# Hybrid attention and pooling block with gated feed-forward, prompt and samples

A Trainium2 kernel in Tile, and a series of changes to it. Each change is traced through the code, then its result is given.

The kernel normalises 1024 prompt tokens and 8 sample tokens, turns them feature-major into `hTh`/`hTl`, and forms k, v, q, pool and gate projections, with each fp32 operand split into a high and a low `F32R` part. Sixteen attention units (block, kv head) run as scores, transpose and values one step apart, and the closures in `fill` put projection matmuls between them as `FILLS` prescribes. Gated attention and pool products are then summed into `Mh`/`Ml`, projected, added to the residual and passed through a gated SiLU feed-forward in four groups. TensorE accumulates in PSUM banks, VectorE and ScalarE evacuate them and, with GpSimd, transform the tiles, and SyncE issues most of the DMAs. The 1032-column tiles come from the pools u1 (28 slots), u2 (7), kp (3), t0p (2) and bcp (1); the tracked tile accesses order the engines, and `defer`/`tick` only move work to a later place in the trace.

## The inputs

The reference program's inputs, by name, type and shape:

~~~text
x_prompt: float32 [1, 1024, 1024]
x_sample: float32 [8, 1, 1024]
cache_k: float32 [1, 8, 128, 2, 64]
cache_v: float32 [1, 8, 128, 2, 64]
state_pool: float32 [1, 8, 15, 512]
norm1: float32 [1, 1024]
w_in: float32 [1, 1024, 3328]
q_norm: float32 [1, 64]
k_norm: float32 [1, 64]
sinks: float32 [1, 8]
pool_mix_w: float32 [1, 4, 128, 128]
pool_scale: float32 [1, 512]
w_pool_proj: float32 [1, 512, 1024]
w_attn_proj: float32 [1, 512, 1024]
w_out: float32 [1, 1024, 1024]
norm2: float32 [1, 1024]
w_gate: float32 [1, 1024, 2816]
w_up: float32 [1, 1024, 2816]
w_down: float32 [1, 2816, 1024]
~~~

## The kernel

This version passes the check below.

~~~python
from contextlib import ExitStack
import concourse.bass as bass
import concourse.tile as tile
from concourse import mybir
from concourse.masks import make_identity
F32 = mybir.dt.float32
F32R = mybir.dt.float32r
I32 = mybir.dt.int32
AF = mybir.ActivationFunctionType
ALU = mybir.AluOpType
AX = mybir.AxisListType
PSUM = bass.MemoryType.PSUM
DRAM = bass.MemoryType.DRAM
P = 128
NS = 8
SEQ = 1024
NT = NS + SEQ
KD = 8
D_FF = 2816
NF = D_FF // P
NEG = -1e30
EPS = 1e-6
CH = ((0, 264), (264, 384), (648, 384))
CB = ((0, 1), (2, 3, 4), (5, 6, 7))
_TC = dict(schedule_with_timeline_sim=True)
FILLS = (2, 2, 2, 1, 1, 1, 1, 1, 1, 1, 1, 1, 1, 1, 1, 2, 3, 8)
NFG = sum(FILLS) - 18
ORDER = (("g", 4), ("e", 0), ("g", 5), ("e", 1), ("g", 6), ("e", 2), ("b", 0), ("b", 1), ("e", 3), ("b", 2), ("b", 3),
         ("b", 4), ("b", 5), ("g", 7), ("b", 6), ("b", 7))
HALF = ((slice(0, 64), slice(64, 128)), (slice(64, 128), slice(0, 64)))
GROUPS = ((0, 6), (6, 12), (12, 18), (18, 22))
def hybrid_step(tc, x_prompt, x_sample, cache_k, cache_v, state_pool, norm1, w_in, q_norm, k_norm, sinks,
                pool_mix_w, pool_scale, w_pool_proj, w_attn_proj, w_out, norm2, w_gate, w_up, w_down,
                y_prompt, y_sample, new_k_prompt, new_v_prompt, new_pool_prompt,
                new_k_sample, new_v_sample, new_pool_sample):
    nc = tc.nc
    V, A, G, T, SP = nc.vector, nc.scalar, nc.gpsimd, nc.tensor, nc.sync
    def pool(name, bufs=1, side="left", **kw):
        es = ExitStack()
        p = es.enter_context(tc.tile_pool(name=name, bufs=bufs, side=side, reuse_waits="tile", **kw))
        return p, es
    def psum_pool(name, bufs):
        es = ExitStack()
        p = es.enter_context(tc.tile_pool(name=name, bufs=bufs, space=PSUM, reuse_waits="tile"))
        return p, es
    const, const_es = pool("const")
    wp, wp_es = pool("wp")
    tmp, tmp_es = pool("tmp", bufs=4)
    scr, scr_es = pool("scr", space=DRAM)
    def t512(name):
        return tmp.tile([P, 512], F32, tag="t512", name=name)
    warm = const.tile([P, 1], F32, name="warm")
    V.memset(warm, 1.0)
    A.activation(warm, warm, AF.Square)
    ident = const.tile([P, P], F32, name="ident")
    make_identity(nc, ident)
    ones = const.tile([P, P], F32, name="ones")
    G.memset(ones, 1.0)
    bones = const.tile([P, P], F32, name="bones")
    G.memset(bones, 0.0)
    G.memset(bones[0:64, 0:64], 1.0)
    G.memset(bones[64:128, 64:128], 1.0)
    mask = const.tile([P, 384], F32, name="mask")
    G.memset(mask, 0.0)
    G.affine_select(out=mask, in_=mask, pattern=[[1, 384]], base=0, channel_multiplier=-1,
                    compare_op=ALU.is_ge, fill=NEG)
    G.affine_select(out=mask, in_=mask, pattern=[[-1, 384]], base=128, channel_multiplier=1,
                    compare_op=ALU.is_ge, fill=NEG)
    icnt = const.tile([P, 16], F32, name="icnt")
    for i in range(16):
        G.memset(icnt[:, i:i + 1], 1.0 / (i + 1))
    bm64 = const.tile([64, 8], F32, name="bm64")
    G.memset(bm64, 1.0)
    G.affine_select(out=bm64, in_=bm64, pattern=[[-8, 8]], base=0, channel_multiplier=1,
                    compare_op=ALU.is_ge, fill=0.0)
    G.affine_select(out=bm64, in_=bm64, pattern=[[8, 8]], base=7, channel_multiplier=-1,
                    compare_op=ALU.is_ge, fill=0.0)
    sinkb = const.tile([P, 8], F32, name="sinkb")
    knb = const.tile([P, 64], F32, name="knb")
    sink64 = const.tile([64, 1], F32, name="sink64")
    def late_vectors():
        SP.dma_start(sinkb, sinks.broadcast_to([P, 8]))
        SP.dma_start(knb, k_norm.broadcast_to([P, 64]))
        for b in range(8):
            SP.dma_start(sink64[8 * b:8 * b + 8, :], sinks.rearrange("o h -> h o"))
    cols = const.tile([P, 22], F32, name="cols")
    g1 = [cols[:, k:k + 1] for k in range(8)]
    g2 = [cols[:, 8 + k:9 + k] for k in range(8)]
    psc = [cols[:, 16 + g:17 + g] for g in range(4)]
    knc = cols[:, 21:22]
    qn8 = const.tile([P, 1], F32, name="qn8")
    rq = const.tile([P, 8, 2, 4], F32, name="rq")
    ssq = const.tile([P, 8, 2, 4], F32, name="ssq")
    qks = const.tile([P, 5, NS], F32, name="qks")
    vst = const.tile([NS, P], F32, name="vst")
    def rsqrt(y, v, n, parts, e):
        a = const.tile([P, 40], F32, tag="rs_a", bufs=2, name="rs_a")[:parts, :n]
        e.tensor_scalar(y.bitcast(I32), v.bitcast(I32), -0.5, 1597463007.0, op0=ALU.mult, op1=ALU.add)
        for _ in range(3):
            e.tensor_mul(a, y, y)
            if e is V:
                V.scalar_tensor_tensor(a, a, -0.5, v, ALU.mult, ALU.mult)
                V.scalar_tensor_tensor(y, a, 1.5, y, ALU.add, ALU.mult)
            else:
                e.tensor_mul(a, a, v)
                e.tensor_scalar(a, a, -0.5, 1.5, op0=ALU.mult, op1=ALU.add)
                e.tensor_mul(y, y, a)
    def rstd_of(ss, n, inv, name, parts=P, e=G):
        v = const.tile([P, 40], F32, tag="rs_v", bufs=2, name="rs_v")[:parts, :n]
        y = const.tile([P, 40], F32, tag="rs_y", bufs=3, name=name)[:parts, :n]
        V.tensor_scalar(v, ss, inv, EPS, op0=ALU.mult, op1=ALU.add)
        rsqrt(y, v, n, parts, e)
        return y
    def wsplit(raw, nk, e=V, p=None, bufs=4):
        hi = (p or wp).tile([P, 4, P], F32R, tag="whi", bufs=bufs, name="whi")[:, :nk]
        lo = (p or wp).tile([P, 4, P], F32R, tag="wlo", bufs=bufs, name="wlo")[:, :nk]
        A.copy(hi, raw)
        e.tensor_sub(lo, raw, hi.bitcast(F32))
        return hi, lo
    def wraw(nk=4):
        return wp.tile([P, 4, P], F32, tag="wraw", bufs=3, name="wraw")[:, :nk]
    def wload(view, k0, k1, c0, e=V):
        us = []
        for k in range(k0, k1, 4):
            n = min(4, k1 - k)
            raw = wraw(n)
            SP.dma_start(raw, view[:, k:k + n, c0:c0 + P])
            us.append((n,) + wsplit(raw, n, e))
        return [(hi[:, i], lo[:, i]) for n, hi, lo in us for i in range(n)]
    def wload_q(j, e=V, p=None, bufs=4):
        us = []
        for k in range(0, 8, 4):
            raw = wraw()
            for half in range(2):
                c0 = 512 + 64 * (j + 4 * half)
                SP.dma_start(raw[:, :, 64 * half:64 * half + 64], win_v[:, k:k + 4, c0:c0 + 64])
            us.append(wsplit(raw, 4, e, p, bufs))
        return [(hi[:, i], lo[:, i]) for hi, lo in us for i in range(4)]
    def wload_attn(c0):
        raw = wraw()
        for half in range(2):
            SP.dma_start(raw[64 * half:64 * half + 64], wap_v[half][:, :, c0:c0 + P])
        hi, lo = wsplit(raw, 4)
        return [(hi[:, i], lo[:, i]) for i in range(4)]
    def mm(ps, ws, rhs):
        n = len(ws)
        for k, (wh, wl) in enumerate(ws):
            xh, xl = rhs(k)
            T.matmul(ps, lhsT=wh, rhs=xh, start=(k == 0), stop=False)
            T.matmul(ps, lhsT=wh, rhs=xl, start=False, stop=False)
            T.matmul(ps, lhsT=wl, rhs=xh, start=False, stop=(k == n - 1))
    def split(hi, lo, src, e=V):
        A.copy(hi, src)
        e.tensor_sub(lo, src, hi.bitcast(F32))
    win_v = w_in[0].rearrange("(k p) c -> p k c", p=P)
    wpp_v = w_pool_proj[0].rearrange("(k p) c -> p k c", p=P)
    wap_v = [w_attn_proj[0][256 * s:256 * s + 256].rearrange("(j p) c -> p j c", p=64) for s in range(2)]
    wo_v = w_out[0].rearrange("(k p) c -> p k c", p=P)
    wg_v = w_gate[0].rearrange("(k p) c -> p k c", p=P)
    wu_v = w_up[0].rearrange("(k p) c -> p k c", p=P)
    wd_v = w_down[0].rearrange("(f p) c -> p f c", p=P)
    xscr = scr.tile([P, KD, NT], F32, name="xscr")
    def shift_caches():
        G.dma_start(new_k_sample[0][:, 0:127], cache_k[0][:, 1:128])
        G.dma_start(new_v_sample[0][:, 0:127], cache_v[0][:, 1:128])
        G.dma_start(new_pool_sample[0][:, 0:14], state_pool[0][:, 1:15])
    pend = []
    def defer(fn, n=1):
        pend.append([n, fn])
    def tick():
        for e in list(pend):
            e[0] -= 1
            if e[0] <= 0:
                pend.remove(e)
                e[1]()
    def flush():
        while pend:
            tick()
    u1, u1_es = pool("u1", bufs=28)
    def unit(p, name, dt=F32):
        return p.tile([P, NT], dt, tag="u", name=name)
    ps1, ps1_es = psum_pool("ps1", 8)
    def bank(name):
        return ps1.tile([P, 512], F32, tag="ps", name=name)
    hTh = [unit(u1, f"hTh{k}", F32R) for k in range(KD)]
    hTl = [unit(u1, f"hTl{k}", F32R) for k in range(KD)]
    QA, QB = [], []
    bcp, bcp_es = pool("bcp", side="right")
    bc1 = unit(bcp, "bc1")
    t0p, t0p_es = pool("t0p", bufs=2, side="right")
    kp, kp_es = pool("kp", bufs=3, side="right")
    kvp, kvp_es = pool("kv", side="right")
    Kh = [unit(kp, f"Kh{kv}", F32R) for kv in range(2)]
    Kl = unit(kp, "Kl", F32R)
    VV = kvp.tile([P, 8, 4, 64], F32R, name="VV")
    st, st_es = pool("st", side="right")
    def vectors(r0, r1):
        rows = t512("rows")
        srcs = [(norm1, 0, 8), (norm2, 8, 8), (pool_scale, 16, 4)]
        for src, r, n in srcs:
            if r0 <= r < r1:
                SP.dma_start(rows[r - r0:r - r0 + n, :P], src.rearrange("o (r c) -> (o r) c", c=P))
        for half in range(2):
            for src, r in ((q_norm, 20), (k_norm, 21)):
                if r0 <= r < r1:
                    SP.dma_start(rows[r - r0:r - r0 + 1, half * 64:half * 64 + 64], src)
        pc = bank("pc")
        T.transpose(pc[:, :r1 - r0], rows[:r1 - r0, :P], ident[:r1 - r0, :r1 - r0])
        V.tensor_copy(cols[:, r0:r1], pc[:, :r1 - r0])
    def vectors2():
        vectors(8, 22)
        V.tensor_scalar(qn8, cols[:, 20:21], 0.125, None, op0=ALU.mult)
    def norm_load(c):
        tiles = []
        if c == 0:
            xt = st.tile([NS, 1024], F32, name="xs")
            SP.dma_start(xt, x_sample[:, 0])
            tiles.append((NS, 0, xt))
        for i, b in enumerate(CB[c]):
            xt = unit(u1, "xr")
            for q in range(2):
                SP.dma_start(xt[:, 512 * q:512 * q + 512], x_prompt[0, b * P:(b + 1) * P, 512 * q:512 * q + 512])
            tiles.append((P, (NS if c == 0 else 0) + P * i, xt))
        return tiles
    def norm_stats(c, tiles):
        nt = len(tiles)
        ss = const.tile([P, 4], F32, tag="ss", bufs=2, name="ss")
        if c == 0:
            V.memset(ss, 1.0)
        for i, (n, off, xt) in enumerate(tiles):
            junk = unit(u1, "junk")
            if i % 2:
                A.activation(junk[:n, :1024], xt[:n, :1024], AF.Square, accum_out=ss[:n, i:i + 1])
            else:
                V.tensor_tensor_reduce(junk[:n, :1024], xt[:n, :1024], xt[:n, :1024], op0=ALU.mult, op1=ALU.add,
                                       scale=1.0, scalar=0.0, accum_out=ss[:n, i:i + 1])
        return rstd_of(ss[:, :nt], nt, 1.0 / 1024, "rstd1")
    def norm_turn(c, tiles):
        c0, N = CH[c]
        for k in range(KD):
            pt = bank("pt")
            for n, off, xt in tiles:
                T.transpose(pt[:, off:off + n], xt[:n, k * P:(k + 1) * P], ident[:n, :n])
            hi, lo = hTh[k][:, c0:c0 + N], hTl[k][:, c0:c0 + N]
            A.activation(hi, pt[:, :N], AF.Copy, scale=g1[k])
            V.scalar_tensor_tensor(lo, pt[:, :N], g1[k], hi.bitcast(F32), ALU.mult, ALU.subtract)
            xT = st.tile([P, 384], F32, tag="xT", bufs=8, name="xT")[:, :N]
            A.copy(xT, pt[:, :N])
            SP.dma_start(xscr[:, k, c0:c0 + N], xT)
    def norm_bc(c, tiles, rstd):
        c0, N = CH[c]
        pb = bank("pb")
        for i, (n, off, xt) in enumerate(tiles):
            dg = t512("dg")
            V.tensor_scalar(dg[:n, :n], ident[:n, :n], rstd[:n, i:i + 1], None, op0=ALU.mult)
            T.matmul(pb[:, off:off + n], lhsT=ones[:n, :], rhs=dg[:n, :n], start=True, stop=True)
        A.copy(bc1[:, c0:c0 + N], pb[:, :N])
    def bc_of(c):
        return bc1[:, CH[c][0]:CH[c][0] + CH[c][1]]
    def rhs_of(hi, lo, c):
        c0, N = CH[c]
        return lambda k: (hi[k][:, c0:c0 + N], lo[k][:, c0:c0 + N])
    def group(ws, hi, lo, c, ps):
        ps = ps[:, :CH[c][1]]
        mm(ps, ws, rhs_of(hi, lo, c))
        return ps
    def do_k(ws, c):
        N, nb, o = CH[c][1], len(CB[c]), (NS if c == 0 else 0)
        b0 = CB[c][0]
        ps = group(ws, hTh, hTl, c, bank("pk"))
        def rest():
            kr = t512("kr")[:, :N]
            V.tensor_mul(kr, ps, bc_of(c))
            if c == 0:
                V.tensor_copy(qks[:, 4], kr[:, :NS])
            def token_major():
                pt = bank("pkt")[:, :nb * P]
                for i in range(nb):
                    T.transpose(pt[:, i * P:(i + 1) * P], kr[:, o + i * P:o + (i + 1) * P], ident)
                sq = t512("ksq")[:, :nb * P]
                A.activation(sq, pt, AF.Square)
                ss = const.tile([P, 8], F32, tag="kss", bufs=2, name="kss")[:, :2 * nb]
                V.reduce_sum(ss, sq.rearrange("p (g d) -> p g d", d=64), axis=AX.X)
                rstd = rstd_of(ss, 2 * nb, 1.0 / 64, "rstdk")
                kt = t512("kt")[:, :nb * P]
                V.tensor_mul(kt.rearrange("p (g d) -> p g d", d=64), pt.rearrange("p (g d) -> p g d", d=64),
                             rstd.unsqueeze(2).broadcast_to([P, 2 * nb, 64]))
                if CB[c][-1] == 7:
                    nk = t512("nk")[:, :P]
                    V.tensor_mul(nk.rearrange("p (g d) -> p g d", d=64),
                                 kt[:, (nb - 1) * P:nb * P].rearrange("p (g d) -> p g d", d=64),
                                 knb.unsqueeze(1).broadcast_to([P, 2, 64]))
                    SP.dma_start(new_k_prompt[0, 0].rearrange("t h d -> t (h d)"), nk)
                def back():
                    pt2 = bank("pk2")[:, :nb * P]
                    for i in range(nb):
                        T.transpose(pt2[:, i * P:(i + 1) * P], kt[:, i * P:(i + 1) * P], ident)
                    sl = slice(b0 * P, (b0 + nb) * P)
                    for kv, (d, e) in enumerate(HALF):
                        A.activation(Kh[kv][d, sl], pt2[d], AF.Copy, scale=knc[d])
                        V.scalar_tensor_tensor(Kl[d, sl], pt2[d], knc[d], Kh[kv][d, sl].bitcast(F32),
                                               ALU.mult, ALU.subtract)
                        G.tensor_copy(Kh[kv][e, sl], Kh[kv][d, sl])
                defer(back, 3)
            tick()
            defer(token_major)
        return rest
    def do_v(ws, c):
        N, nb, o = CH[c][1], len(CB[c]), (NS if c == 0 else 0)
        b0 = CB[c][0]
        ps = group(ws, hTh, hTl, c, bank("pv"))
        def rest():
            vr = t512("vr")[:, :N]
            V.tensor_mul(vr, ps, bc_of(c))
            def token_major():
                pt = bank("pvt")
                for i in range(nb):
                    T.transpose(pt[:, i * P:(i + 1) * P], vr[:, o + i * P:o + (i + 1) * P], ident)
                if c == 0:
                    T.transpose(pt[:NS, 384:512], vr[:, :NS], ident)
                vb = VV[:, b0:b0 + nb]
                split(vb[:, :, 0:4:3], vb[:, :, 1:3], pt[:, :nb * P].rearrange("p (b g d) -> p b g d", g=2, d=64))
                if c == 0:
                    V.tensor_copy(vst, pt[:NS, 384:512])
                    SP.dma_start(new_v_sample[0, :, 127].rearrange("b h d -> b (h d)"), vst)
                if CB[c][-1] == 7:
                    nv = t512("nv")[:, :P]
                    V.tensor_copy(nv, pt[:, (nb - 1) * P:nb * P])
                    SP.dma_start(new_v_prompt[0, 0].rearrange("t h d -> t (h d)"), nv)
            tick()
            defer(token_major)
        return rest
    def do_q(ws, c, j, bank, last=False):
        c0, N = CH[c]
        nb, o, b0 = len(CB[c]), (NS if c == 0 else 0), CB[c][0]
        if c == 0:
            QA.append(unit(u1, f"QA{j}", F32R))
            QB.append(unit(u1, f"QB{j}", F32R))
        ps = group(ws, hTh, hTl, c, bank("pq"))
        def rest():
            qr = t512("qr")[:, :N]
            V.tensor_mul(qr, ps, bc_of(c))
            qa, qb = QA[j][:, c0:c0 + N], QB[j][:, c0:c0 + N]
            for q, (d, e) in zip((qa, qb), HALF):
                A.activation(q[d], qr[d], AF.Copy, scale=qn8[d])
            sq = t512("qsq")[:, :N]
            A.activation(sq, qr, AF.Square)
            for q, (d, e) in zip((qa, qb), HALF):
                V.scalar_tensor_tensor(q[e], qr[d], qn8[d], q[d].bitcast(F32), ALU.mult, ALU.subtract)
            if c == 0:
                V.tensor_copy(qks[:, j], qr[:, :NS])
            def stats():
                pt = bank("pqt")[:, :nb * P]
                for i in range(nb):
                    T.transpose(pt[:, i * P:(i + 1) * P], sq[:, o + i * P:o + (i + 1) * P], ident)
                V.reduce_sum(ssq[:, b0:b0 + nb, :, j], pt.rearrange("p (b g d) -> p b g d", g=2, d=64), axis=AX.X)
                if last:
                    r = rstd_of(ssq[:, b0:b0 + nb].rearrange("p b g j -> p (b g j)"), nb * 8, 1.0 / 64, "rstdq")
                    V.tensor_copy(rq[:, b0:b0 + nb].rearrange("p b g j -> p (b g j)"), r)
            tick()
            defer(stats)
        return rest
    vectors(0, 8)
    tl = [norm_load(0)]
    wk = wload(win_v, 0, 8, 1024, G)
    wv = wload(win_v, 0, 8, 1152, G)
    wq = wload_q(0, G, st, 2)
    tl.append(norm_load(1))
    norm_turn(0, tl[0])
    after = [do_k(wk, 0)]
    rs = [norm_stats(0, tl[0])]
    after.append(do_v(wv, 0))
    norm_turn(1, tl[1])
    after.append(do_q(wq, 0, 0, bank))
    vectors2()
    tl.append(norm_load(2))
    norm_bc(0, tl[0], rs[0])
    rs.append(norm_stats(1, tl[1]))
    rk = do_k(wk, 1)
    for f in after:
        f()
    norm_turn(2, tl[2])
    rv = do_v(wv, 1)
    norm_bc(1, tl[1], rs[1])
    rk()
    rv()
    late_vectors()
    do_q(wq, 1, 0, bank)()
    rs.append(norm_stats(2, tl[2]))
    rk = do_k(wk, 2)
    rv = do_v(wv, 2)
    norm_bc(2, tl[2], rs[2])
    rk()
    rv()
    do_q(wq, 2, 0, bank)()
    wqs = {}
    for j in (1, 2):
        wqs[j] = wload_q(j)
        do_q(wqs[j], 0, j, bank)()
    flush()
    st_es.close()
    ps1_es.close()
    at, at_es = pool("at", bufs=2, side="right")
    ps2, ps2_es = psum_pool("ps2", 1)
    u = [unit(u1, f"uu{g}") for g in range(4)]
    def ptile(tag, name):
        return ps2.tile([P, 512], F32, tag=tag, bufs=2, name=name)
    tm = [unit(t0p, f"t{m}") for m in range(2)]
    class Att:
        pass
    def att_scores(b, kv):
        q0 = NS + P * b
        d = HALF[kv][0]
        k0 = P * max(b - 1, 0)
        mk = mask[:, 0:256] if b else mask[:, 128:384]
        a = Att()
        a.pr = pr = at.tile([P, 4, 256], F32, tag="p", bufs=3, name="pr")
        mx = at.tile([P, 4], F32, tag="mx", bufs=3, name="mx")
        nm = at.tile([P, 4], F32, tag="nm", bufs=3, name="nm")
        dn = at.tile([P, 4], F32, tag="dn", bufs=3, name="dn")
        es = at.tile([P, 4], F32, tag="es", bufs=3, name="es")
        q_all = (QA, QB)[kv]
        kh = Kh[kv][:, k0:k0 + 256]
        kl = Kl[d, k0:k0 + 256]
        for jp in range(2):
            s = ptile("s", "s")
            for jj in range(2):
                j = 2 * jp + jj
                sv = s[:, 256 * jj:256 * jj + 256]
                T.matmul(sv, lhsT=q_all[j][:, q0:q0 + P], rhs=kh, start=True, stop=False)
                T.matmul(sv, lhsT=q_all[j][d, q0:q0 + P], rhs=kl, start=False, stop=True)
            for jj in range(2):
                j = 2 * jp + jj
                V.tensor_tensor_reduce(pr[:, j], s[:, 256 * jj:256 * jj + 256], mk, op0=ALU.add, op1=ALU.max,
                                       scale=rq[:, b, kv, j:j + 1], scalar=sinkb[:, 4 * kv + j:4 * kv + j + 1],
                                       accum_out=mx[:, j:j + 1])
        V.tensor_scalar(nm, mx, -1.0, None, op0=ALU.mult)
        V.tensor_sub(es, sinkb[:, 4 * kv:4 * kv + 4], mx)
        for j in range(4):
            A.activation(pr[:, j], pr[:, j], AF.Exp, bias=nm[:, j:j + 1], accum_out=dn[:, j:j + 1])
        A.activation(es, es, AF.Exp)
        V.tensor_add(dn, dn, es)
        V.reciprocal(dn, dn)
        for j in range(4):
            if j == 0:
                a.ins = G.tensor_scalar(pr[:, j], pr[:, j], dn[:, j:j + 1], None, op0=ALU.mult)
            elif j == 3:
                A.activation(pr[:, j], pr[:, j], AF.Copy, scale=dn[:, j:j + 1])
            else:
                V.tensor_scalar(pr[:, j], pr[:, j], dn[:, j:j + 1], None, op0=ALU.mult)
        return a
    def att_transpose(b, kv, a):
        a.ph, a.pl = {}, {}
        for hf in range(min(b + 1, 2)):
            pt = ptile("t", "pt")
            for j in range(4):
                T.transpose(pt[:, P * j:P * j + P], a.pr[:, j, P * hf:P * hf + P], ident)
            a.ph[hf] = at.tile([P, 512], F32R, tag="ph", bufs=3, name="ph")
            a.pl[hf] = at.tile([P, 512], F32R, tag="pl", bufs=3, name="pl")
            split(a.ph[hf], a.pl[hf], pt)
    yt = [None]
    def att_values(b, kv, a):
        q0 = NS + P * b
        d, e = HALF[kv]
        if kv == 0:
            yt[0] = t512("yt")
        y = yt[0]
        py = ptile("y", "py")
        n = min(b + 1, 2)
        for hf in range(n):
            vv = VV[:, max(b - 1, 0) + hf, 2 * kv:2 * kv + 2].rearrange("p g d -> p (g d)")
            T.matmul(py, lhsT=vv, rhs=a.ph[hf], start=(hf == 0), stop=False)
            T.matmul(py, lhsT=vv, rhs=a.pl[hf], start=False, stop=(hf == n - 1))
        A.copy(y[d], py[e])
        V.tensor_add(y[d], py[d], y[d])
        if kv == 1:
            for j in range(4):
                a.ya = A.copy(QA[j][:, q0:q0 + P], y[:, P * j:P * j + P])
            for j in range(4):
                a.yv = V.tensor_sub(QB[j][:, q0:q0 + P], y[:, P * j:P * j + P], QA[j][:, q0:q0 + P].bitcast(F32))
    sums = const.tile([P, 4, 8], F32, name="sums")
    def pool_state():
        sm = t512("sps")
        SP.dma_start(sm[:120], state_pool[0].rearrange("b t c -> (b t) c"))
        pt = ptile("t", "pts")
        for g in range(4):
            T.transpose(pt[:, 120 * g:120 * g + 120], sm[:120, P * g:P * g + P], ident[:120, :120])
        stT = pt[:, 0:480].rearrange("p (g b t) -> p g b t", g=4, b=8)
        for g in range(4):
            V.reduce_sum(sums[:, g], stT[:, g, :, 16 - (2 << g):15], axis=AX.X)
    def u_group(g, c):
        c0, N = CH[c]
        if c == 0:
            wu_[0] = wload(win_v, 0, 8, P * g)
        ps = group(wu_[0], hTh, hTl, c, ptile("mm", "pu"))
        V.tensor_mul(u[g][:, c0:c0 + N], ps, bc_of(c))
        tick()
    wu_ = [None]
    def pool_means(g):
        w = 2 << g
        ug = u[g]
        po = bank3("po")
        T.transpose(po[:15, 0:P], ug[:, NT - 15:NT], ident)
        T.transpose(po[:NS, P:2 * P], ug[:, 0:NS], ident)
        ob = t512("ob")
        V.tensor_copy(ob[:15, 0:P], po[:15, 0:P])
        V.tensor_copy(ob[:NS, P:2 * P], po[:NS, P:2 * P])
        SP.dma_start(new_pool_prompt[0, 0, :, P * g:P * g + P], ob[:15, 0:P])
        SP.dma_start(new_pool_sample[0, :, 14, P * g:P * g + P], ob[:NS, P:2 * P])
        V.tensor_add(sums[:, g], sums[:, g], ug[:, 0:NS])
        src = ug[:, NS:NT]
        sw = [unit(u2 if g < 3 else u1, "sw")[:, :SEQ] for _ in range(min(2, g + 1))]
        for i in range(g + 1):
            d = 1 << i
            dst = sw[i % 2]
            V.tensor_add(dst[:, d:], src[:, d:], src[:, :SEQ - d])
            V.tensor_copy(dst[:, :d], src[:, :d])
            src = dst
        out = ug[:, NS:NT]
        hd = const.tile([P, 16], F32, tag="hd", bufs=2, name="hd")[:, :w]
        V.tensor_mul(hd, src[:, :w], icnt[:, :w])
        V.tensor_sub(hd, hd, out[:, :w])
        V.scalar_tensor_tensor(out, src, 1.0 / w, out, ALU.mult, ALU.subtract)
        V.tensor_copy(out[:, :w], hd)
        V.scalar_tensor_tensor(ug[:, 0:NS], sums[:, g], 1.0 / w, ug[:, 0:NS], ALU.mult, ALU.subtract)
        Eh.append(unit(u2 if g < 3 else u1, "Eh", F32R))
        El.append(unit(u2 if g < 3 else u1, "El", F32R))
        for c0, N in CH:
            split(Eh[g][:, c0:c0 + N], El[g][:, c0:c0 + N], ug[:, c0:c0 + N])
    def sample_attention():
        sm = at.tile([P, 40], F32, tag="sm", bufs=1, name="sqs")
        A.activation(sm, qks.rearrange("p j b -> p (j b)"), AF.Square)
        pss = ptile("t", "pss")
        T.matmul(pss[:, :40], lhsT=bones, rhs=sm, start=True, stop=True)
        r = rstd_of(pss[:, :40], 40, 1.0 / 64, "rstds")
        V.tensor_mul(qks.rearrange("p j b -> p (j b)"), qks.rearrange("p j b -> p (j b)"), r)
        V.tensor_scalar(qks[:, 0:4], qks[:, 0:4], qn8, None, op0=ALU.mult)
        V.tensor_scalar(qks[:, 4], qks[:, 4], knc, None, op0=ALU.mult)
        yield
        pk = ptile("t", "pkn")
        T.transpose(pk[:NS, :P], qks[:, 4], ident)
        kn = t512("kns")
        V.tensor_copy(kn[:NS, :P], pk[:NS, :P])
        SP.dma_start(new_k_sample[0, :, 127].rearrange("b h d -> b (h d)"), kn[:NS, :P])
        sS = t512("sS")[:64, :130]
        for g in range(4):
            qb = t512("qb")[:, :128].rearrange("p (b s) -> p b s", b=2)
            G.memset(qb, 0.0)
            for i in range(2):
                b = 2 * g + i
                for kv in range(2):
                    V.tensor_copy(qb[64 * kv:64 * kv + 64, i, 8 * b + 4 * kv:8 * b + 4 * kv + 4],
                                  qks[64 * kv:64 * kv + 64, 0:4, b])
            ck = t512("ck").rearrange("p (b c) -> p b c", b=4)
            SP.dma_start(ck[:, 0:2], cache_k[0, 2 * g:2 * g + 2].rearrange("b t h d -> t b (h d)"))
            pkt = ptile("t", "pkt")
            kT = t512("kT")
            for i in range(2):
                T.transpose(pkt[:, P * i:P * i + P], ck[:, i], ident)
            V.tensor_copy(kT[:, 0:260].rearrange("p (b c) -> p b c", b=2)[:, :, 0:P],
                          pkt[:, 0:256].rearrange("p (b c) -> p b c", b=2))
            V.tensor_copy(kT[:, 0:260].rearrange("p (b c) -> p b c", b=2)[:, :, P:P + 1],
                          qks[:, 4, 2 * g:2 * g + 2].unsqueeze(2))
            yield
            pS = ptile("t", "pS")
            for i in range(2):
                T.matmul(pS[:64, :129], lhsT=qb[:, i], rhs=kT[:, 130 * i:130 * i + 129],
                         start=(i == 0), stop=(i == 1))
            if g == 0:
                V.tensor_copy(sS[:, :129], pS[:64, :129])
            else:
                V.tensor_add(sS[:, :129], sS[:, :129], pS[:64, :129])
            yield
        mx = at.tile([64, 4], F32, tag="smx", bufs=1, name="smx")
        V.reduce_max(mx[:, 0:1], sS[:, :129], axis=AX.X)
        V.tensor_tensor(mx[:, 0:1], mx[:, 0:1], sink64, op=ALU.max)
        V.tensor_scalar(mx[:, 1:2], mx[:, 0:1], -1.0, None, op0=ALU.mult)
        A.activation(sS[:, :129], sS[:, :129], AF.Exp, bias=mx[:, 1:2], accum_out=mx[:, 2:3])
        A.activation(mx[:, 3:4], sink64, AF.Exp, bias=mx[:, 1:2])
        V.tensor_add(mx[:, 2:3], mx[:, 2:3], mx[:, 3:4])
        V.reciprocal(mx[:, 2:3], mx[:, 2:3])
        V.tensor_scalar(sS[:, :129], sS[:, :129], mx[:, 2:3], None, op0=ALU.mult)
        z = at.tile([64, 8], F32, tag="sz", bufs=1, name="sz")
        V.tensor_scalar(z, bm64, sS[:, 128:129], None, op0=ALU.mult)
        yield
        pp = ptile("t", "pp")
        T.transpose(pp[:, 0:64], sS[:, 0:P], ident[:64, :64])
        T.transpose(pp[:NS, 64:128], z, ident[:64, :64])
        pz = t512("pz")
        pT, zT = pz[:, 0:64], pz[:NS, 64:128]
        V.tensor_copy(pT, pp[:, 0:64])
        V.tensor_copy(zT, pp[:NS, 64:128])
        cvs = []
        for g in range(2):
            cv = t512("cv").rearrange("p (b c) -> p b c", b=4)
            SP.dma_start(cv, cache_v[0, 4 * g:4 * g + 4].rearrange("b t h d -> t b (h d)"))
            cvs.append(cv)
        yield
        pY = ptile("t", "pY")
        T.matmul(pY[:, 0:64], lhsT=vst, rhs=zT, start=True, stop=False)
        for b in range(8):
            T.matmul(pY[:, 8 * b:8 * b + 8], lhsT=cvs[b // 4][:, b % 4], rhs=pT[:, 8 * b:8 * b + 8],
                     start=False, stop=(b == 7))
        yv = pY[:, 0:64].rearrange("p (b h) -> p h b", h=8)
        for kv in range(2):
            d = slice(64 * kv, 64 * kv + 64)
            for j in range(4):
                A.copy(QA[j][d, 0:NS], yv[d, 4 * kv + j])
        for kv in range(2):
            d = slice(64 * kv, 64 * kv + 64)
            for j in range(4):
                V.tensor_sub(QB[j][d, 0:NS], yv[d, 4 * kv + j], QA[j][d, 0:NS].bitcast(F32))
    if True:
        wqs[3] = wload_q(3)
        bq = lambda name: ptile("mm" if name == "pq" else "t", name)
        do_q(wqs[3], 0, 3, bq, True)()
        def q_fill(j, c, load, last=False):
            if load:
                wqs[j] = wload_q(j)
            do_q(wqs[j], c, j, bq, last)()
        fill = [lambda a=a: q_fill(*a) for a in ((3, 1, False), (2, 1, False), (1, 1, True, True),
                                                 (1, 2, False), (2, 2, True), (3, 2, True, True))]
        fill += [lambda g=g, c=c: u_group(g, c) for g in range(4) for c in range(3)]
        wg = [None]
        def gate_fill(m, c):
            if c == 0:
                wg[0] = wload(win_v, 0, 8, 2304 + P * m)
                if m > 1:
                    tm.append(unit(kp, f"t{m}"))
            ps = group(wg[0], hTh, hTl, c, ptile("mm", "pg0"))
            V.tensor_mul(tm[m][:, CH[c][0]:CH[c][0] + CH[c][1]], ps, bc_of(c))
            tick()
        fill += [lambda m=m, c=c: gate_fill(m, c) for m in range(8) for c in range(3)][:NFG]
        flush()
        pool_state()
        sample = sample_attention()
        units = [(b, kv) for b in range(8) for kv in range(2)]
        live = {}
        for i, nf in enumerate(FILLS):
            if i < 16:
                live[i] = att_scores(*units[i])
            for _ in range(nf):
                fill.pop(0)()
            if not nf:
                tick()
            if 0 <= i - 1 < 16:
                att_transpose(*units[i - 1], live[i - 1])
            if 0 <= i - 2 < 16:
                att_values(*units[i - 2], live[i - 2])
            if i >= 3:
                next(sample, None)
        for _ in sample:
            pass
        flush()
    ps2_es.close()
    at_es.close()
    kvp_es.close()
    u2, u2_es = pool("u2", bufs=7, side="right")
    ps3, ps3_es = psum_pool("ps3", 8)
    def bank3(name):
        return ps3.tile([P, 512], F32, tag="p2" if name == "po" else "ps", bufs=2 if name == "po" else 6, name=name)
    with tc.issue_after(live[15].ins.ins):
        shift_caches()
    Eh, El = [], []
    raw = wraw()
    SP.dma_start(raw, pool_mix_w[0].rearrange("g c d -> c g d"))
    mh, ml = wsplit(raw, 4)
    def mix(g):
        for c in range(3):
            c0, N = CH[c]
            ps = bank3("pm")[:, :N]
            mm(ps, [(mh[:, g], ml[:, g])], lambda k: (Eh[g][:, c0:c0 + N], El[g][:, c0:c0 + N]))
            A.activation(Eh[g][:, c0:c0 + N], ps, AF.Copy, scale=psc[g])
            V.scalar_tensor_tensor(El[g][:, c0:c0 + N], ps, psc[g], Eh[g][:, c0:c0 + N].bitcast(F32),
                                   ALU.mult, ALU.subtract)
    def gate(col0, m, out, ws=None, c_from=0):
        ws = ws or wload(win_v, 0, 8, col0 + P * m)
        for c in range(c_from, 3):
            c0, N = CH[c]
            ps = group(ws, hTh, hTl, c, bank3("pg"))
            V.tensor_mul(out[:, c0:c0 + N], ps, bc_of(c))
            A.activation(out[:, c0:c0 + N], out[:, c0:c0 + N], AF.Sigmoid)
            tick()
    with tc.issue_after(live[15].ya.ins):
        for m in range(len(tm)):
            n = NT if m < NFG // 3 else CH[NFG % 3][0]
            A.activation(tm[m][:, :n], tm[m][:, :n], AF.Sigmoid)
    def attn_gate(m):
        if m == len(tm):
            tm.append(unit(kp if m < 5 else u2 if m < 6 else u1, f"t{m}"))
        gate(2304, m, tm[m], wg[0] if m * 3 < NFG else None, max(NFG - m * 3, 0))
    def attn_proj(m):
        ws = wload_attn(P * m)
        for c in range(3):
            c0, N = CH[c]
            ps = group(ws, QA, QB, c, bank3("pa"))
            V.tensor_mul(tm[m][:, c0:c0 + N], ps, tm[m][:, c0:c0 + N])
            tick()
    for what, m in ORDER:
        if what == "e":
            with tc.issue_after(live[15].yv.ins):
                pool_means(m)
        elif what == "g":
            attn_gate(m)
        elif what == "b":
            attn_proj(m)
    sg = []
    for m in range(8):
        sg.append(unit(u1, f"sg{m}"))
        gate(1280, m, sg[m])
        if m < 4:
            mix(m)
    Mh, Ml = [], []
    for m in range(8):
        ws = wload(wpp_v, 0, 4, P * m)
        Mh.append(unit(u1, "mh", F32R))
        Ml.append(unit(u1, "ml", F32R))
        for c in range(3):
            c0, N = CH[c]
            ps = group(ws, Eh, El, c, bank3("pb2"))
            s = sg[m][:, c0:c0 + N]
            V.tensor_mul(s, ps, s)
            V.tensor_add(s, tm[m][:, c0:c0 + N], s)
            split(Mh[m][:, c0:c0 + N], Ml[m][:, c0:c0 + N], s)
    x2 = []
    for m in range(8):
        x2m = unit(u1 if m > 4 else kp if m > 1 else t0p, f"x2_{m}")
        SP.dma_start(x2m, xscr[:, m])
        x2.append(x2m)
    h2h = [unit(u1 if k < 5 else u2, f"h2h{k}", F32R) for k in range(8)]
    h2l = [unit(u1 if k < 4 else u2, f"h2l{k}", F32R) for k in range(8)]
    bc2 = unit(bcp, "bc2")
    acc = [None] * 3
    def out_proj(ws, m, c):
        c0, N = CH[c]
        ps = group(ws, Mh, Ml, c, bank3("pw"))
        xv = x2[m][:, c0:c0 + N]
        V.tensor_add(xv, ps, xv)
        hi, lo = h2h[m][:, c0:c0 + N], h2l[m][:, c0:c0 + N]
        A.activation(hi, xv, AF.Copy, scale=g2[m])
        V.scalar_tensor_tensor(lo, xv, g2[m], hi.bitcast(F32), ALU.mult, ALU.subtract)
        if m == 0:
            acc[c] = bank3("acc")[:, :N]
            A.activation(acc[c], xv, AF.Square)
        else:
            sq = t512("sq2")[:, :N]
            A.activation(sq, xv, AF.Square)
            if m < 7:
                V.tensor_add(acc[c], acc[c], sq)
            else:
                V.tensor_add(sq, acc[c], sq)
                acc[c] = sq
        tick()
    def norm2_stats(c):
        c0, N = CH[c]
        nb, o = len(CB[c]), (NS if c == 0 else 0)
        segs = ([(0, NS)] if o else []) + [(o + P * i, P) for i in range(nb)]
        nt = len(segs)
        pst = bank3("pst")
        ss = const.tile([P, 4], F32, tag="ss", bufs=2, name="ss2")
        if o:
            V.memset(ss, 1.0)
        for i, (off, n) in enumerate(segs):
            T.matmul(pst[:n, 2 * i:2 * i + 2], lhsT=acc[c][:, off:off + n], rhs=ones[:, 0:2], start=True, stop=True)
        if o:
            V.tensor_copy(ss[:NS, 0:1], pst[:NS, 0:1])
            V.tensor_copy(ss[:, 1:nt], pst[:, 2:2 * nt:2])
        else:
            ss = pst[:, 0:2 * nt:2]
        rstd = rstd_of(ss[:, :nt], nt, 1.0 / 1024, "rstd2")
        def spread():
            pb = bank3("pb3")
            for i, (off, n) in enumerate(segs):
                dg = t512("dg2")
                V.tensor_scalar(dg[:n, :n], ident[:n, :n], rstd[:n, i:i + 1], None, op0=ALU.mult)
                T.matmul(pb[:, off:off + n], lhsT=ones[:n, :], rhs=dg[:n, :n], start=True, stop=True)
            A.copy(bc2[:, c0:c0 + N], pb[:, :N])
        defer(spread, 2)
    for m in range(8):
        ws = wload(wo_v, 0, 8, P * m)
        for c in range(3):
            out_proj(ws, m, c)
            if m == 7:
                defer(lambda c=c: norm2_stats(c))
    def m_gate(ws, c):
        c0, N = CH[c]
        ps = group(ws, h2h, h2l, c, bank3("pg2"))
        s = t512("sl")[:, :N]
        tick()
        V.tensor_mul(s, ps, bc2[:, c0:c0 + N])
        A.activation(s, s, AF.Silu)
        return s
    def m_up(ws, c, s, sh, sl):
        c0, N = CH[c]
        ps = group(ws, h2h, h2l, c, bank3("pu2"))
        V.tensor_mul(s, s, bc2[:, c0:c0 + N])
        V.tensor_mul(s, ps, s)
        split(sh[:, c0:c0 + N], sl[:, c0:c0 + N], s)
        tick()
    for f0, f1 in GROUPS:
        sh, sl = [], []
        for f in range(f0, f1):
            sh.append(unit(u1, "sh", F32R))
            sl.append(unit(u1, "sl", F32R))
            wg, wu = wload(wg_v, 0, 8, P * f), wload(wu_v, 0, 8, P * f)
            ss = [m_gate(wg, c) for c in range(3)]
            for c in range(3):
                m_up(wu, c, ss[c], sh[-1], sl[-1])
        last = f1 == NF
        for m in range(8):
            ws = wload(wd_v, f0, f1, P * m)
            for c in range(3):
                c0, N = CH[c]
                ps = group(ws, sh, sl, c, bank3("pd"))
                V.tensor_add(x2[m][:, c0:c0 + N], ps, x2[m][:, c0:c0 + N])
                tick()
                def store(m=m, c=c, c0=c0):
                    nb, o, b0 = len(CB[c]), (NS if c == 0 else 0), CB[c][0]
                    po = bank3("po3")
                    for i in range(nb):
                        T.transpose(po[:, P * i:P * i + P], x2[m][:, c0 + o + P * i:c0 + o + P * i + P], ident)
                    ob = t512("ob3")
                    if o:
                        T.transpose(po[:NS, 384:512], x2[m][:, 0:NS], ident)
                        ys = t512("ys")
                        A.copy(ys[:NS, :P], po[:NS, 384:512])
                        SP.dma_start(y_sample[:, 0, P * m:P * m + P], ys[:NS, :P])
                    A.copy(ob[:, :nb * P], po[:, :nb * P])
                    SP.dma_start(
                        y_prompt[0, P * b0:P * (b0 + nb), P * m:P * m + P].rearrange("(b p) c -> p b c", p=P),
                        ob[:, :nb * P].rearrange("p (b c) -> p b c", c=P))
                if last:
                    defer(store)
    flush()
    for e in (u2_es, kp_es, t0p_es, bcp_es, ps3_es, u1_es, scr_es, tmp_es, wp_es, const_es):
        e.close()
_INS = ["x_prompt", "x_sample", "cache_k", "cache_v", "state_pool", "norm1", "w_in", "q_norm", "k_norm", "sinks",
        "pool_mix_w", "pool_scale", "w_pool_proj", "w_attn_proj", "w_out", "norm2", "w_gate", "w_up", "w_down"]
_OUTS = [(1, 1024, 1024), (8, 1, 1024), (1, 1, 128, 2, 64), (1, 1, 128, 2, 64), (1, 1, 15, 512),
         (1, 8, 128, 2, 64), (1, 8, 128, 2, 64), (1, 8, 15, 512)]
def kernel(**inputs):
    import numpy as _np
    import concourse.bacc as _bacc
    from concourse.bass_utils import run_bass_kernel_spmd as _run
    nc = _bacc.Bacc("TRN2", target_bir_lowering=False, num_devices=1)
    arrays, args = {}, []
    for name in _INS:
        a = _np.ascontiguousarray(inputs[name])
        arrays[f"in_{name}_dram"] = a
        args.append(nc.dram_tensor(f"in_{name}_dram", a.shape, mybir.dt.from_np(a.dtype), kind="ExternalInput").ap())
    for i, shape in enumerate(_OUTS):
        args.append(nc.dram_tensor(f"out_{i}_dram", shape, F32, kind="ExternalOutput").ap())
    with tile.TileContext(nc, schedule_with_timeline_sim=True) as tc:
        hybrid_step(tc, *args)
    r = _run(nc, [arrays], core_ids=[0])
    return tuple(r.results[0][f"out_{i}_dram"] for i in range(len(_OUTS)))
~~~

## The check

Each version is built for the chip and then run in the instruction-level simulator with its race detector on. The run must end, and the outputs must be finite and agree with the reference within bounds. A version can fail by a data race (a PSUM bank conflict among them), a semaphore race, a deadlock, NaN or inf, wrong values, a read of memory that it has not written, or a refusal by the build. The simulator fills memory that was never written with NaN and refuses most reads of bytes that still belong to an earlier tile. Tile gives a tile its slot at its first write; tiles of one tag take their slots in the order in which the code first writes them, while other ready work may be reordered; a deadlock over slots is found when the kernel is built.

## Change 1, to the kernel above

~~~diff
--- before.py
+++ after.py
@@ -23,10 +23,8 @@
 CH = ((0, 264), (264, 384), (648, 384))
 CB = ((0, 1), (2, 3, 4), (5, 6, 7))
 _TC = dict(schedule_with_timeline_sim=True)
-FILLS = (2, 2, 2, 1, 1, 1, 1, 1, 1, 1, 1, 1, 1, 1, 1, 2, 3, 8)
-NFG = sum(FILLS) - 18
-ORDER = (("g", 4), ("e", 0), ("g", 5), ("e", 1), ("g", 6), ("e", 2), ("b", 0), ("b", 1), ("e", 3), ("b", 2), ("b", 3),
-         ("b", 4), ("b", 5), ("g", 7), ("b", 6), ("b", 7))
+FILLS = (2, 2, 2, 1, 1, 1, 1, 1, 1, 1, 1, 1, 1, 1, 1, 2, 3, 4)
+NG = 3
 HALF = ((slice(0, 64), slice(64, 128)), (slice(64, 128), slice(0, 64)))
 GROUPS = ((0, 6), (6, 12), (12, 18), (18, 22))
 def hybrid_step(tc, x_prompt, x_sample, cache_k, cache_v, state_pool, norm1, w_in, q_norm, k_norm, sinks,
@@ -624,13 +622,13 @@
         wg = [None]
         def gate_fill(m, c):
             if c == 0:
-                wg[0] = wload(win_v, 0, 8, 2304 + P * m)
+                wg[0] = wload(win_v, 0, 8, 1280 + P * m)
                 if m > 1:
                     tm.append(unit(kp, f"t{m}"))
             ps = group(wg[0], hTh, hTl, c, ptile("mm", "pg0"))
             V.tensor_mul(tm[m][:, CH[c][0]:CH[c][0] + CH[c][1]], ps, bc_of(c))
             tick()
-        fill += [lambda m=m, c=c: gate_fill(m, c) for m in range(8) for c in range(3)][:NFG]
+        fill += [lambda m=m, c=c: gate_fill(m, c) for m in range(NG) for c in range(3)]
         flush()
         pool_state()
         sample = sample_attention()
@@ -682,42 +680,35 @@
             A.activation(out[:, c0:c0 + N], out[:, c0:c0 + N], AF.Sigmoid)
             tick()
     with tc.issue_after(live[15].ya.ins):
-        for m in range(len(tm)):
-            n = NT if m < NFG // 3 else CH[NFG % 3][0]
-            A.activation(tm[m][:, :n], tm[m][:, :n], AF.Sigmoid)
-    def attn_gate(m):
-        if m == len(tm):
-            tm.append(unit(kp if m < 5 else u2 if m < 6 else u1, f"t{m}"))
-        gate(2304, m, tm[m], wg[0] if m * 3 < NFG else None, max(NFG - m * 3, 0))
-    def attn_proj(m):
-        ws = wload_attn(P * m)
+        for m in range(NG):
+            A.activation(tm[m], tm[m], AF.Sigmoid)
+    for m in range(NG, 8):
+        tm.append(unit(kp if m < 5 else u2 if m < 6 else u1, f"t{m}"))
+        g = m - NG
+        if g < 4:
+            with tc.issue_after(live[15].yv.ins):
+                pool_means(g)
+            defer(lambda g=g: mix(g), 4)
+        gate(1280, m, tm[m])
+    flush()
+    for m in range(8):
+        ws = wload(wpp_v, 0, 4, P * m)
         for c in range(3):
             c0, N = CH[c]
-            ps = group(ws, QA, QB, c, bank3("pa"))
+            ps = group(ws, Eh, El, c, bank3("pa"))
             V.tensor_mul(tm[m][:, c0:c0 + N], ps, tm[m][:, c0:c0 + N])
-            tick()
-    for what, m in ORDER:
-        if what == "e":
-            with tc.issue_after(live[15].yv.ins):
-                pool_means(m)
-        elif what == "g":
-            attn_gate(m)
-        elif what == "b":
-            attn_proj(m)
     sg = []
     for m in range(8):
-        sg.append(unit(u1, f"sg{m}"))
-        gate(1280, m, sg[m])
-        if m < 4:
-            mix(m)
+        sg.append(unit(u2 if m < 6 else u1, f"sg{m}"))
+        gate(2304, m, sg[m])
     Mh, Ml = [], []
     for m in range(8):
-        ws = wload(wpp_v, 0, 4, P * m)
+        ws = wload_attn(P * m)
         Mh.append(unit(u1, "mh", F32R))
         Ml.append(unit(u1, "ml", F32R))
         for c in range(3):
             c0, N = CH[c]
-            ps = group(ws, Eh, El, c, bank3("pb2"))
+            ps = group(ws, QA, QB, c, bank3("pb2"))
             s = sg[m][:, c0:c0 + N]
             V.tensor_mul(s, ps, s)
             V.tensor_add(s, tm[m][:, c0:c0 + N], s)
~~~

The change computes three pool gates, columns 1280, as attention fills, runs pool_means, deferred mix and the pool projection into tm next, and leaves the 2304 gates and wload_attn products for sg. Two things are to be checked: whether u1, u2 and kp have a free slot at each first write in the new order, and whether every mix(g) has rewritten Eh[g] and El[g] before the projection reads them.

When attention ends, u1's 28 slots hold 16 `hTh`/`hTl`, 8 `QA`/`QB` and 4 `u[g]` tiles. `FILLS` pops all 18 + 9 entries; `t2` is first written at `i` = 17, after the last `att_scores`, and with `t3` and `t4` fills the three kp slots of `Kh` and `Kl`. In u2, `Eh`/`El` for g < 3 and `t5` make 7, since each `sw` is last read before the first `split`. In u1, `Eh[3]`, `El[3]`, `t6` and `t7` replace the `u[g]`. The projection reads `Eh`/`El` last, so `sg0` to `sg5` get six u2 slots and `sg6`, `sg7` two of u1. `Mh`/`Ml` take the 16 `hTh`/`hTl` slots. After them `x2_5` to `x2_7`, five `h2h` and four `h2l` take the 12 u1 slots of `QA`/`QB`, `t6`, `t7`, `sg6` and `sg7`, the other seven `h2h`/`h2l` the 7 of u2, and `x2_2` to `x2_4` those of kp. Each time the old tile's last reader is traced first.

`defer(lambda g=g: mix(g), 4)` counts four ticks and each `gate` gives three, so `mix(g)` runs at the next gate's first tick, `mix(3)` inside `gate(1280, 7, tm[7])`. `flush()` follows, then the projection loop, which therefore reads all four rewrites. `V.tensor_add` still sums one gated pool and one gated attention term.

Verdict: it passes the check.

Result: the version passed the check.

## Change 2, to the kernel above

~~~diff
--- before.py
+++ after.py
@@ -624,7 +624,7 @@
         wg = [None]
         def gate_fill(m, c):
             if c == 0:
-                wg[0] = wload(win_v, 0, 8, 2304 + P * m)
+                wg[0] = wload(win_v, 0, 8, 1280 + P * m)
                 if m > 1:
                     tm.append(unit(kp, f"t{m}"))
             ps = group(wg[0], hTh, hTl, c, ptile("mm", "pg0"))
~~~

The change makes gate_fill load its weights from w_in columns starting at 1280 + P * m instead of 2304 + P * m. Two things are to be checked: whether each tm[m] holds the gate that belongs to the product attn_proj forms with it, and whether the wg[0] that attn_gate takes over carries the same columns as its own 2304 load.

`NFG` is 31 - 18 = 13, so `gate_fill` runs for m = 0 to 3 in all three chunks and for m = 4 in chunk 0. Its products, after `AF.Sigmoid`, are what `attn_proj(m)` multiplies with `group(ws, QA, QB, c, bank3("pa"))`. `attn_gate` names column 2304 for that attention product, and `gate(1280, m, sg[m])` names 1280 for the pool product. With the changed line `tm[0]` to `tm[3]`, and 264 columns of `tm[4]`, hold sigmoids of the 1280 block.

`attn_gate(4)` passes `wg[0]` because 12 < 13, with `c_from` = 13 - 12 = 1. In `gate` the expression `ws or wload(win_v, 0, 8, col0 + P * m)` then skips the 2304 load, so chunks 1 and 2 of `tm[4]` also come from 1280 + 512. Only m = 5 to 7 load 2304.

Five of eight attention blocks thus carry the pool gate into `Mh`/`Ml`. Each `out_proj` contracts over all eight blocks, so every column of `y_prompt` and `y_sample` gets wrong values, while slots and slices stay legal.

Verdict: it gives wrong values.

Result: the version gave wrong values.

~~~text
output 0 (1, 1024, 1024): relative error 1.581e-01 (under 2e-2 is asked for); farthest at (0, 895, 489): -0.6663643717765808 for -1.7707431316375732
output 1 (8, 1, 1024): relative error 1.558e-01 (under 2e-2 is asked for); farthest at (3, 0, 627): -0.4770677983760834 for -1.307958722114563
output 2 (1, 1, 128, 2, 64): relative error 6.011e-07 (under 2e-2 is asked for); farthest at (0, 0, 118, 0, 32): -1.9930614233016968 for -1.9930658340454102
output 3 (1, 1, 128, 2, 64): relative error 6.379e-07 (under 2e-2 is asked for); farthest at (0, 0, 63, 1, 14): 1.4415377378463745 for 1.4415427446365356
output 4 (1, 1, 15, 512): relative error 6.232e-07 (under 2e-2 is asked for); farthest at (0, 0, 2, 474): 2.2336089611053467 for 2.233604669570923
[cut]
~~~

## Change 3, to the kernel above

~~~diff
--- before.py
+++ after.py
@@ -23,8 +23,8 @@
 CH = ((0, 264), (264, 384), (648, 384))
 CB = ((0, 1), (2, 3, 4), (5, 6, 7))
 _TC = dict(schedule_with_timeline_sim=True)
-FILLS = (2, 2, 2, 1, 1, 1, 1, 1, 1, 1, 1, 1, 1, 1, 1, 2, 3, 8)
-NFG = sum(FILLS) - 18
+FILLS = (2, 2, 2) + (1,) * 12 + (2, 3, 7)
+NFG = sum(FILLS) - 16
 ORDER = (("g", 4), ("e", 0), ("g", 5), ("e", 1), ("g", 6), ("e", 2), ("b", 0), ("b", 1), ("e", 3), ("b", 2), ("b", 3),
          ("b", 4), ("b", 5), ("g", 7), ("b", 6), ("b", 7))
 HALF = ((slice(0, 64), slice(64, 128)), (slice(64, 128), slice(0, 64)))
~~~

The change rewrites FILLS with a last entry of 7 instead of 8 and sets NFG to sum(FILLS) - 16. Two things are to be checked: whether the pops that FILLS counts run every gate_fill entry that NFG admits to fill, and whether attn_gate(4) receives through wg[0] and c_from the weights and chunks that tm[4] still lacks.

The new tuple sums to 6 + 12 + 12 = 30, so `NFG` is 14 and `fill` holds 6 + 12 + 14 = 32 entries. The loop pops 30 of them. The two left over are `gate_fill(4, 0)` and `gate_fill(4, 1)`; the last ones run belong to m = 3. So `tm` has four tiles and `wg[0]` still holds the weights of m = 3.

`attn_gate(4)` finds `m == len(tm)` and appends a kp tile. As 12 < 14 it passes `wg[0]` and `c_from` = 14 - 12 = 2, so `gate` writes only columns 648 to 1031, and columns 0 to 647 have no writer ahead of `attn_proj(4)`. `t2` and `t3` took two of the three kp slots of `Kh` and `Kl`, so `tm[4]` takes the third, whose old tile `att_scores` read last.

`attn_proj(4)` at c = 0 then reads `tm[4][:, 0:264]` in `V.tensor_mul`: bytes that still belong to that `Kh` or `Kl` tile. Chunk 2 is wrong as well, being a gate from m = 3's columns, but that shows only in compared outputs, and the refused read comes first.

Verdict: it reads memory that it has not written, or goes out of bounds.

Result: the version read memory that it had not written, or went out of bounds.

~~~text
RuntimeError: Attempt to read data for sbuf tensor t4_3354 (id: 461) accessed memory that's potentially conflicting with
  - Kl_156 (line 181, 
~~~
